# A change to a kernel

A Trainium2 kernel in Tile for eight cores. Each change is traced through the code before it is run; then its result is given, and at the end why.

## The inputs

From the reference program:

~~~python
D_MODEL = 2048
BATCH = 1
SEQ = 512
DEPTH = 2
N_MIXERS = 2
N_SSD_LAYERS = (DEPTH + 1) // 2
N_SB_LAYERS = DEPTH // 2
PLE_DIM = 256
SSD_EXPAND = 2
SSD_D_INNER = SSD_EXPAND * D_MODEL
SSD_HEAD_DIM = 64
SSD_N_HEADS = SSD_D_INNER // SSD_HEAD_DIM
SSD_N_GROUPS = 8
SSD_HEADS_PER_GROUP = SSD_N_HEADS // SSD_N_GROUPS
SSD_D_STATE = 128
SSD_D_CONV = 4
SSD_CHUNK = 128
SSD_CONV_DIM = SSD_D_INNER + 2 * SSD_N_GROUPS * SSD_D_STATE
SSD_IN_DIM = SSD_D_INNER + SSD_CONV_DIM + SSD_N_HEADS
SB_HEAD_DIM = 128
SB_N_HEADS = D_MODEL // SB_HEAD_DIM
SB_WIDTH = SB_N_HEADS * SB_HEAD_DIM
SB_QBLOCK = 128
NORM_EPS = 1e-6
GATED_NORM_EPS = 1e-5
kernel_name = "ssd_stickbreaking_interleaved_ple"
_drawn_inputs = setup_float32
def setup_float32(seed: int = 0) -> dict:
    key = jax.random.key(0)
    ks = jax.random.split(key, 24)
    f32 = jnp.float32
    nrm = lambda k, shape, sc: jax.random.normal(k, shape, f32) * sc
    dt0 = jnp.exp(jax.random.uniform(ks[7], (N_SSD_LAYERS, SSD_N_HEADS), f32)
                  * (math.log(0.1) - math.log(0.001)) + math.log(0.001))
    return {
        "x": nrm(ks[0], (BATCH, SEQ, D_MODEL), 1.0),
        "p": nrm(ks[1], (DEPTH, BATCH, SEQ, PLE_DIM), 1.0),
        "norm_w": 1.0 + nrm(ks[2], (DEPTH, D_MODEL), 0.02),
        "ssd_in_w": nrm(ks[3], (N_SSD_LAYERS, D_MODEL, SSD_IN_DIM), D_MODEL ** -0.5),
        "ssd_conv_w": nrm(ks[4], (N_SSD_LAYERS, SSD_D_CONV, SSD_CONV_DIM), SSD_D_CONV ** -0.5),
        "ssd_conv_b": nrm(ks[5], (N_SSD_LAYERS, SSD_CONV_DIM), 0.02),
        "ssd_dt_bias": dt0 + jnp.log(-jnp.expm1(-dt0)),
        "ssd_a_log": jnp.log(jax.random.uniform(ks[8], (N_SSD_LAYERS, SSD_N_HEADS), f32, 1.0, 16.0)),
        "ssd_d": 1.0 + nrm(ks[9], (N_SSD_LAYERS, SSD_N_HEADS), 0.02),
        "ssd_gnorm_w": 1.0 + nrm(ks[10], (N_SSD_LAYERS, SSD_D_INNER), 0.02),
        "ssd_out_w": nrm(ks[11], (N_SSD_LAYERS, SSD_D_INNER, D_MODEL), SSD_D_INNER ** -0.5),
        "sb_in_w": nrm(ks[12], (N_SB_LAYERS, D_MODEL, 4 * SB_WIDTH), D_MODEL ** -0.5),
        "sb_qn_w": 1.0 + nrm(ks[13], (N_SB_LAYERS, SB_HEAD_DIM), 0.02),
        "sb_kn_w": 1.0 + nrm(ks[14], (N_SB_LAYERS, SB_HEAD_DIM), 0.02),
        "sb_out_w": nrm(ks[15], (N_SB_LAYERS, SB_WIDTH, D_MODEL), SB_WIDTH ** -0.5),
        "ple_norm_w": 1.0 + nrm(ks[16], (DEPTH, D_MODEL), 0.02),
        "ple_gate_w": nrm(ks[17], (DEPTH, D_MODEL, D_MODEL), D_MODEL ** -0.5),
        "ple_proj_w": nrm(ks[18], (DEPTH, PLE_DIM, D_MODEL), 0.5 * PLE_DIM ** -0.5),
    }
def setup_float32(seed=0):
    import zlib
    import numpy as np
    out = dict(_drawn_inputs(seed))
    spreads = {}
    factors = {'ssd_conv_b': 2.789,
     'ssd_d': 5.352,
     'ssd_gnorm_w': 4.082,
     'sb_qn_w': 8.0,
     'sb_kn_w': 8.0,
     'ple_norm_w': 8.0}
    for name, (base, spread) in spreads.items():
        noise = np.random.default_rng([zlib.crc32(name.encode()), seed]).standard_normal(out[name].shape)
        drawn = base * np.exp(spread * noise) if base else spread * noise
        out[name] = __import__('jax').numpy.asarray(drawn.astype(out[name].dtype))
    for name, factor in factors.items():
        out[name] = (out[name] * factor).astype(out[name].dtype)
    return out
def setup_inputs():
    return {k: jnp.asarray(v).astype(jnp.bfloat16) for k, v in setup_float32(0).items()}
~~~

## The kernel

This version passes the check below.

~~~python
from concourse import bass, mybir
from concourse.masks import make_identity
BF = mybir.dt.bfloat16
F32 = mybir.dt.float32
ACT = mybir.ActivationFunctionType
ALU = mybir.AluOpType
GROUPS = [list(range(8))]
NCH = 4
L = 128
D = 2048
KT = 16
EPS = 1e-6
GEPS = 1e-5
def input_shard_spec():
    ax = ("core_a", "core_b", "hbm")
    return {
        "x": (None, None, ax),
        "norm_w": (None, ax),
        "ssd_dt_bias": (None, ax),
        "ssd_a_log": (None, ax),
        "ssd_d": (None, ax),
        "ssd_gnorm_w": (None, ax),
        "ssd_out_w": (None, None, ax),
        "sb_out_w": (None, None, ax),
        "ple_norm_w": (None, ax),
        "ple_gate_w": (None, None, ax),
        "ple_proj_w": (None, None, ax),
    }
def bc_in(ap, n):
    p, m = ap.shape
    return ap.unsqueeze(2).to_broadcast([p, m, n])
def bc_mid(ap, n):
    p, m = ap.shape
    return ap.unsqueeze(1).to_broadcast([p, n, m])
def kernel(tc, ins, outs):
    nc = tc.nc
    ins = {k: v[tuple(slice(None) for _ in v.shape)] for k, v in ins.items()}
    V, S, P, T, SP = nc.vector, nc.scalar, nc.gpsimd, nc.tensor, nc.sync
    pid_sp = nc.sync.partition_id()
    pid_ac = nc.scalar.partition_id()
    x = ins["x"][0]
    in_w = ins["ssd_in_w"][0]
    sb_w = ins["sb_in_w"][0]
    out = outs[0][0]
    P0_cm = tc.tile_pool(name="keep", bufs=1)
    P0 = P0_cm.__enter__()
    work_cm = tc.tile_pool(name="work", bufs=2)
    work = work_cm.__enter__()
    ps_mm_cm = tc.tile_pool(name="psmm", bufs=4, space=bass.MemoryType.PSUM)
    ps_mm = ps_mm_cm.__enter__()
    ps_tp_cm = tc.tile_pool(name="pstp", bufs=2, space=bass.MemoryType.PSUM)
    ps_tp = ps_tp_cm.__enter__()
    ps_sm_cm = tc.tile_pool(name="pssm", bufs=2, space=bass.MemoryType.PSUM)
    ps_sm = ps_sm_cm.__enter__()
    def mm(shape):
        return ps_mm.tile(shape, F32, name="mm", tag="mm")
    def tpp(shape):
        return ps_tp.tile(shape, BF, name="tp", tag="tp")
    def smp(shape):
        return ps_sm.tile(shape, F32, name="sm", tag="sm")
    def f520(nm):
        return work.tile([128, 520], F32, name=nm, tag="f520", bufs=5)
    def b512(nm):
        return work.tile([128, 512], BF, name=nm, tag="b512", bufs=8)
    def f256(nm):
        return work.tile([128, 256], F32, name=nm, tag="f256", bufs=4)
    def b256(nm):
        return work.tile([128, 256], BF, name=nm, tag="b256", bufs=5)
    def heads(ap):
        return ap.rearrange("p (h d) -> p h d", h=8)
    ygat = [P0.tile([128, 8, 4, L], BF, name=f"ygat{c}") for c in range(NCH)]
    agp = [P0.tile([128, 2, 8, 129], F32, name=f"agp{i}") for i in range(2)]
    agat = [agp[c // 2][:, c % 2] for c in range(NCH)]
    bgat = [P0.tile([128, 8, 129], F32, name=f"bgat{c}")[:] for c in range(NCH)]
    ogat = [ygat[c][:, :, 0:2, :] for c in range(NCH)]
    W_out = P0.tile([128, 32, 256], BF, name="W_out")
    W_pr = P0.tile([128, 4, 256], BF, name="W_pr")
    W_g0 = P0.tile([128, KT, 256], BF, name="W_g0")
    W_x = P0.tile([128, KT, 512], BF, name="W_x")
    W_bc = P0.tile([128, 2, KT, 128], BF, name="W_bc")
    W_z = P0.tile([128, KT, 512], BF, name="W_z")
    W_dt = P0.tile([128, KT, 8], BF, name="W_dt")
    W_vg = W_x
    W_qk = [P0.tile([128, 8, 512], BF, name="W_qk0")[:], W_bc[:].rearrange("p a k c -> p (a k c)").rearrange("p (k c) -> p k c", c=512)]
    wz = W_z[:].rearrange("p k c -> p (k c)").rearrange("p (a k c) -> p a k c", a=2, c=256)
    W_so, W_g1 = wz[:, 0], wz[:, 1]
    h = P0.tile([128, NCH, 256], F32, name="h")
    p_sb = h[:].bitcast(BF).rearrange("p c (l f) -> p (c l) f", l=2)
    xs = P0.tile([128, NCH, 256], BF, name="xs")
    pph = P0.tile([128, 2 * NCH, 256], BF, name="pph")
    ident = P0.tile([128, 128], BF, name="ident")
    one_bf = P0.tile([1, 128], BF, name="one_bf")
    qk_w = P0.tile([128, 1], F32, name="qk_w")
    U_bf = P0.tile([128, 128], BF, name="U_bf")
    SL_bf = P0.tile([128, 128], BF, name="SL_bf")
    mats = P0.tile([128, 3, 128], F32, name="mats")
    nhalf = P0.tile([128, 8], F32, name="nhalf")
    halfc = P0.tile([128, 1], F32, name="halfc")
    cols = P0.tile([128, 64], F32, name="cols")
    rows24 = P0.tile([128, 24], F32, name="rows24")
    diagD = P0.tile([128, 4, 128], BF, name="diagD")
    rb = P0.tile([128, 512], F32, name="rb")
    xpre = P0.tile([128, 6, 259], BF, name="xpre")
    dec = [P0.tile([128, 8, 128], BF, name=f"dec{c}") for c in range(NCH)]
    stf = P0.tile([128, 512], F32, name="stf")
    stage = P0.tile([40, 128], BF, name="stage")
    nstage = P0.tile([4, 128], BF, name="nstage")
    srow = P0.tile([1, 24], BF, name="srow")
    dt = P0.tile([128, NCH * 8], F32, name="dt")
    adt = P0.tile([128, NCH * 8], F32, name="adt")
    ex = P0.tile([128, 3, NCH * 8], F32, name="ex")
    dv = P0.tile([128, 4, NCH * 8], F32, name="dv")
    ea = P0.tile([128, 8], F32, name="ea")
    kT = P0.tile([128, 2, 512], BF, name="kT")
    vv = P0.tile([128, NCH, 256], BF, name="vv")
    order_cm = tc.manual_schedule()
    order_cm.__enter__()
    sbv = sb_w.rearrange("(k p) (j c) -> p k j c", p=128, j=4)
    cw, cb = ins["ssd_conv_w"][0], ins["ssd_conv_b"]
    NW0, NW1, PN, GN, CW, CB, QN = 0, 2, 4, 8, 12, 36, 42
    def row(c0, n):
        return stage[c0 - 4:c0 - 4 + n, :]
    def load_x(q):
        return SP.dma_start(
            out=W_x[:, :, q * 256:(q + 1) * 256],
            in_=in_w[:, bass.ds(pid_sp * 512 + 4096 + q * 256, 256)].rearrange("(k p) c -> p k c", p=128),
        )
    SP.dma_start(out=xs[:], in_=x.rearrange("(c p) f -> p c f", p=128))
    S.dma_start(out=nstage[:], in_=ins["norm_w"].rearrange("l (k p) -> (l k) p", p=128))
    P.dma_start(out=srow[:, 0:8], in_=ins["ssd_dt_bias"])
    P.dma_start(out=srow[:, 8:16], in_=ins["ssd_a_log"])
    P.dma_start(out=srow[:, 16:24], in_=ins["ssd_d"])
    SP.dma_start(out=row(PN, 4), in_=ins["ple_norm_w"].rearrange("l (k p) -> (l k) p", p=128))
    SP.dma_start(out=row(GN, 4), in_=ins["ssd_gnorm_w"][0].rearrange("(k p) -> k p", p=128))
    for t in range(4):
        S.dma_start(out=row(CW + 4 * t, 4), in_=cw[t, bass.ds(pid_ac * 512, 512)].rearrange("(k p) -> k p", p=128))
    S.dma_start(out=row(CW + 16, 4), in_=cw[:, bass.ds(pid_ac * 128 + 4096, 128)])
    S.dma_start(out=row(CW + 20, 4), in_=cw[:, bass.ds(pid_ac * 128 + 5120, 128)])
    SP.dma_start(out=row(QN, 1), in_=ins["sb_qn_w"])
    SP.dma_start(out=row(QN + 1, 1), in_=ins["sb_kn_w"])
    SP.dma_start(out=row(CB, 4), in_=cb[0, bass.ds(pid_sp * 512, 512)].rearrange("(k p) -> k p", p=128))
    SP.dma_start(out=row(CB + 4, 1), in_=cb[:, bass.ds(pid_sp * 128 + 4096, 128)])
    SP.dma_start(out=row(CB + 5, 1), in_=cb[:, bass.ds(pid_sp * 128 + 5120, 128)])
    load_x(0)
    def load_rest(after):
        d = SP.dma_start(out=W_dt[:], in_=in_w[:, bass.ds(pid_sp * 8 + 10240, 8)].rearrange("(k p) c -> p k c", p=128))
        tc.add_manual_dep(d.ins, after.ins.name, mybir.DependencyInfo(mybir.DependencyClass.Sync, mybir.DependencyReason.DATA), reason="the gathers go first")
        load_x(1)
        for i in range(2):
            SP.dma_start(out=W_bc[:, i], in_=in_w[:, bass.ds(pid_sp * 128 + 8192 + 1024 * i, 128)].rearrange("(k p) c -> p k c", p=128))
        for q in range(2):
            SP.dma_start(
                out=W_z[:, q * 8:(q + 1) * 8, :],
                in_=in_w[q * 1024:(q + 1) * 1024, bass.ds(pid_sp * 512, 512)].rearrange("(k p) c -> p k c", p=128),
            )
        for q in range(4):
            SP.dma_start(
                out=W_out[:, q * 8:(q + 1) * 8, :],
                in_=ins["ssd_out_w"][0, q * 1024:(q + 1) * 1024, :].rearrange("(k p) c -> p k c", p=128),
            )
        SP.dma_start(out=W_pr[:], in_=ins["ple_proj_w"].rearrange("l (k p) c -> p (l k) c", p=128))
        SP.dma_start(out=p_sb, in_=ins["p"].rearrange("l b (c q) f -> q (l b c) f", q=128))
        for q in range(2):
            SP.dma_start(out=W_g0[:, q * 8:(q + 1) * 8, :], in_=ins["ple_gate_w"][0, q * 1024:(q + 1) * 1024, :].rearrange("(k p) c -> p k c", p=128))
        for j in range(2):
            SP.dma_start(out=W_qk[0][:, :, j * 256:(j + 1) * 256], in_=sbv[:, 0:8, j, bass.ds(pid_sp * 256, 256)])
    def load_vg():
        for j in range(2):
            SP.dma_start(out=W_vg[:, :, j * 256:(j + 1) * 256], in_=sbv[:, :, 2 + j, bass.ds(pid_sp * 256, 256)])
    def load_k():
        for j in range(2):
            SP.dma_start(out=W_qk[1][:, :, j * 256:(j + 1) * 256], in_=sbv[:, 8:16, j, bass.ds(pid_sp * 256, 256)])
    def load_tail():
        for q in range(2):
            SP.dma_start(out=W_so[:, q * 8:(q + 1) * 8, :], in_=ins["sb_out_w"][0, q * 1024:(q + 1) * 1024, :].rearrange("(k p) c -> p k c", p=128))
        for q in range(2):
            SP.dma_start(out=W_g1[:, q * 8:(q + 1) * 8, :], in_=ins["ple_gate_w"][1, q * 1024:(q + 1) * 1024, :].rearrange("(k p) c -> p k c", p=128))
    make_identity(nc, ident[:])
    V.memset(nhalf[:], -0.5)
    V.memset(halfc[:], 0.5)
    V.memset(mats[:], 1.0)
    V.memset(one_bf[:], 1.0)
    P.affine_select(out=mats[:, 0, :], in_=mats[:, 0, :], pattern=[[1, 128]], compare_op=ALU.is_ge, fill=0.0, base=0, channel_multiplier=-1)
    P.affine_select(out=mats[:, 1, :], in_=mats[:, 1, :], pattern=[[-1, 128]], compare_op=ALU.is_gt, fill=0.0, base=0, channel_multiplier=1)
    tps = tpp([128, 4])
    T.transpose(tps[:], nstage[:], ident[0:4, 0:4])
    V.tensor_copy(cols[:, 0:4], tps[:])
    def tapcol(t, j):
        i = CW + (4 * t + j if j < 4 else 16 + 4 * (j - 4) + t)
        return cols[:, i:i + 1]
    cc_cm = tc.collective(
        replica_groups=GROUPS,
        shared_outs=[t[:] for t in (*ygat, *agp)] + bgat,
        sems=7 * NCH,
    )
    cc = cc_cm.__enter__()
    sems = iter(cc.sems)
    def bcast(dst, src, pat):
        sem = next(sems)
        inc = cc.remote_dma_broadcast_einops(dst, src, remote_sem=sem, repeat=pat)
        cc.wait_inc(sem, inc, acquire=[dst])
    def rstd_of(dst, src, n, scale, eps):
        m = work.tile([128, 8], F32, name="rst", tag="rst", bufs=4)
        V.tensor_scalar(m[:, 0:n], src, scale, eps, op0=ALU.mult, op1=ALU.add)
        P.tensor_tensor(out=dst, in0=m[:, 0:n], in1=nhalf[:, 0:n], op=ALU.pow)
    def send_pay(src, sq, wcol):
        pay = work.tile([128, 129], F32, name="pay", tag="pay", bufs=4)
        junk = b256("junk")
        pt = tpp([128, 2, 128])
        for j in range(2):
            T.transpose(pt[:, j, :], src[:, j * 128:(j + 1) * 128], ident[:])
        S.activation(junk[:], sq, ACT.Square, accum_out=pay[:, 128:129])
        last = V.tensor_tensor(pay[:, 0:128].bitcast(BF).rearrange("p (j t) -> p j t", j=2), pt[:], bc_in(cols[:, wcol:wcol + 2], 128), op=ALU.mult)
        return pay, last
    def send(src, sq, wcol, gat):
        pay, last = send_pay(src, sq, wcol)
        bcast(gat, pay[:], "R p f -> S p R f")
        return last
    def recv_rstd(c, gat, scale, eps, nm):
        ssum = work.tile([128, 1], F32, name="ssum", tag="ssum")
        V.tensor_reduce(ssum[:], gat[c][:, :, 128:129].rearrange("p r o -> p (r o)"), axis=mybir.AxisListType.X, op=ALU.add)
        r = work.tile([128, 1], F32, name=nm, tag=nm, bufs=4)
        rstd_of(r[:], ssum[:], 1, scale, eps)
        return r
    def hview(gat, c, kk):
        return gat[c][:, kk // 2, (kk % 2) * 64:(kk % 2) * 64 + 64].bitcast(BF)
    for c in range(NCH):
        last = send(xs[:, c, :], xs[:, c, :], NW0, agat[c])
    load_rest(last)
    V.tensor_copy(U_bf[:], mats[:, 0, :])
    V.tensor_copy(SL_bf[:], mats[:, 1, :])
    V.memset(xpre[:, :, 0:3], 0.0)
    tps = tpp([128, 40])
    T.transpose(tps[:], stage[:], ident[0:40, 0:40])
    V.tensor_copy(cols[:, 4:44], tps[:])
    V.tensor_scalar(qk_w[:], cols[:, QN:QN + 1], cols[:, QN + 1:QN + 2], 128.0 ** -0.5, op0=ALU.mult, op1=ALU.mult)
    rps = smp([128, 24])
    T.matmul(rps[:], lhsT=one_bf[:], rhs=srow[:], start=True, stop=True)
    V.tensor_copy(rows24[:], rps[:])
    for j in range(4):
        P.tensor_tensor(out=diagD[:, j, :].rearrange("p (a d) -> p a d", a=2), in0=ident[:].rearrange("p (a d) -> p a d", a=2), in1=bc_in(rows24[:, 16 + 2 * j:18 + 2 * j], 64), op=ALU.mult)
    rx = []
    def norm_rows(c):
        r = recv_rstd(c, agat, 1.0 / D, EPS, "rx")
        rx.append(r)
        dg = work.tile([128, 129], F32, name="dg", tag="pay", bufs=4)
        V.tensor_scalar(dg[:, 0:128], ident[:], r[:], None, op0=ALU.mult)
        ps = smp([128, 128])
        T.matmul(ps[:], lhsT=mats[:, 2, :], rhs=dg[:, 0:128], start=True, stop=True)
        S.activation(rb[:, c * L:(c + 1) * L], ps[:], ACT.Copy)
    def decays():
        dtp = smp([128, NCH, 8])
        for c in range(NCH):
            for k in range(KT):
                T.matmul(dtp[:, c, :], lhsT=hview(agat, c, k), rhs=W_dt[:, k, :], start=(k == 0), stop=(k == KT - 1))
            V.scalar_tensor_tensor(dv[:, 0, c * 8:(c + 1) * 8], dtp[:, c, :], rx[c][:], rows24[:, 0:8], op0=ALU.mult, op1=ALU.add)
        S.activation(dv[:, 1, :], dv[:, 0, :], ACT.Abs)
        S.activation(dv[:, 2, :], dv[:, 1, :], ACT.Exp, scale=-1.0)
        S.activation(dv[:, 3, :], dv[:, 2, :], ACT.Ln, bias=1.0)
        S.activation(ea[:], rows24[:, 8:16], ACT.Exp)
        V.scalar_tensor_tensor(dt[:], dv[:, 0, :], 0.0, dv[:, 3, :], op0=ALU.max, op1=ALU.add)
        V.scalar_tensor_tensor(adt[:].rearrange("p (c h) -> p c h", c=NCH), dt[:].rearrange("p (c h) -> p c h", c=NCH), -1.0, bc_mid(ea[:], NCH), op0=ALU.mult, op1=ALU.mult)
    def decay_cols():
        exs = smp([128, 3, NCH * 8])
        for i in range(3):
            T.matmul(exs[:, i, :], lhsT=mats[:, i, :], rhs=adt[:], start=True, stop=True)
        S.activation(ex[:], exs[:], ACT.Exp)
    def decay_mat(c):
        rh = f520("rh")[:].bitcast(BF)[:, 0:1024]
        rh3 = heads(rh)
        (V if c % 2 else P).tensor_tensor(out=rh3, in0=bc_mid(U_bf[:], 8), in1=bc_in(adt[:, c * 8:(c + 1) * 8], 128), op=ALU.mult)
        for q in range(2):
            sg = smp([128, 4, 128])
            T.matmul(sg[:], lhsT=SL_bf[:], rhs=rh3[:, q * 4:(q + 1) * 4, :], start=True, stop=True)
            S.activation(dec[c][:, q * 4:(q + 1) * 4, :], sg[:], ACT.Exp)
    xbc = {}
    zs = {}
    accs = {}
    def xproj(hf, j):
        t0 = hf * 256
        if hf not in xbc:
            xbc[hf] = work.tile([128, 6, 256], BF, name="xbc", tag="xbc", bufs=2)
        ps = mm([128, 256])
        for k in range(KT):
            w = W_x[:, k, j * 128:(j + 1) * 128] if j < 4 else W_bc[:, j - 4, k, :]
            T.matmul(ps[:], lhsT=w, rhs=agp[hf][:, :, k // 2, (k % 2) * 64:(k % 2) * 64 + 64].bitcast(BF), start=(k == 0), stop=(k == KT - 1))
        if hf == 1:
            V.tensor_copy(xpre[:, j, 0:3], xpre[:, j, 256:259])
        V.tensor_tensor(xpre[:, j, 3:259], ps[:], rb[:, t0:t0 + 256], op=ALU.mult)
        acc = f256("acc")
        S.activation(acc[:], xpre[:, j, 3:259], ACT.Identity, scale=tapcol(3, j), bias=cols[:, CB + j:CB + j + 1])
        for t in range(3):
            V.scalar_tensor_tensor(acc[:], xpre[:, j, t:t + 256], tapcol(t, j), acc[:], op0=ALU.mult, op1=ALU.add)
        accs[hf, j] = acc
    def silu(hf, j):
        S.activation(xbc[hf][:, j, :], accs[hf, j][:], ACT.Silu)
    def zproj(c):
        ps = mm([128, 512])
        for k in range(KT):
            T.matmul(ps[:], lhsT=hview(agat, c, k), rhs=W_z[:, k, :], start=(k == 0), stop=(k == KT - 1))
        z = b512("z")
        S.activation(z[:], ps[:], ACT.Silu, scale=rx[c][:])
        zs[c] = z
    def embed(lc):
        pp_ = tpp([128, 2, 128])
        for j in range(2):
            T.transpose(pp_[:, j, :], p_sb[:, lc, j * 128:(j + 1) * 128], ident[:])
        pT = b256("pT")
        S.activation(pT[:].rearrange("p (j t) -> p j t", j=2), pp_[:], ACT.Copy)
        yield
        ps = smp([128, 256])
        for j in range(2):
            T.matmul(ps[:], lhsT=pT[:, j * 128:(j + 1) * 128], rhs=W_pr[:, (lc // NCH) * 2 + j, :], start=(j == 0), stop=(j == 1))
        S.activation(pph[:, lc, :], ps[:], ACT.Copy, scale=0.5)
        yield
    stb = {}
    def scan_chunk(c):
        hf, o = c // 2, (c % 2) * 128
        xb = xbc[hf]
        dt_c = dt[:, c * 8:(c + 1) * 8]
        sp = smp([128, 128])
        T.matmul(sp[:], lhsT=xb[:, 4, o:o + 128], rhs=xb[:, 5, o:o + 128], start=True, stop=True)
        pt = tpp([128, 5, 128])
        for j in range(5):
            T.transpose(pt[:, j, :], xb[:, j, o:o + 128], ident[:])
        scm = b256("scm")
        V.tensor_tensor(scm[:, 0:128], sp[:], U_bf[:], op=ALU.mult)
        M = dec[c]
        V.tensor_tensor(M[:], dec[c][:], bc_mid(scm[:, 0:128], 8), op=ALU.mult)
        xdt = b512("xdt")
        V.tensor_tensor(heads(xdt[:]), pt[:, 0:4, :].rearrange("p j (a d) -> p (j a) d", a=2), bc_in(dt_c, 64), op=ALU.mult)
        if c < NCH - 1:
            Bt = b256("Bt")
            S.activation(Bt[:, 0:128], pt[:, 4, :], ACT.Copy)
            xde = b512("xde")
            P.tensor_tensor(out=heads(xde[:]), in0=heads(xdt[:]), in1=bc_in(ex[:, 1, c * 8:(c + 1) * 8], 64), op=ALU.mult)
        yield
        yd = mm([128, 512])
        for j in range(4):
            T.matmul(yd[:, j * 128:(j + 1) * 128], lhsT=xb[:, j, o:o + 128], rhs=diagD[:, j, :], start=(j == 0), stop=False, skip_group_check=True)
        for hh in range(8):
            T.matmul(yd[:, hh * 64:(hh + 1) * 64], lhsT=M[:, hh, :], rhs=xdt[:, hh * 64:(hh + 1) * 64], start=False, stop=(hh == 7), skip_group_check=True)
        y = b512("y")
        if c > 0:
            yo = mm([128, 512])
            T.matmul(yo[:], lhsT=xb[:, 5, o:o + 128], rhs=stb[c][:], start=True, stop=True)
            t1 = f520("t1")[:, 0:512]
            V.tensor_tensor(heads(t1), heads(yo[:]), bc_in(ex[:, 0, c * 8:(c + 1) * 8], 64), op=ALU.mult)
            V.tensor_tensor(t1, t1, yd[:], op=ALU.add)
            V.tensor_tensor(y[:], t1, zs[c][:], op=ALU.mult)
        else:
            V.tensor_tensor(y[:], yd[:], zs[c][:], op=ALU.mult)
        yn = b512("yn")
        gss = work.tile([128, 1], F32, name="gss", tag="gss")
        S.activation(yn[:], y[:], ACT.Square, accum_out=gss[:])
        rg = work.tile([128, 1], F32, name="rg", tag="rg")
        rstd_of(rg[:], gss[:], 1, 1.0 / 512, GEPS)
        V.tensor_scalar(yn[:], y[:], rg[:], None, op0=ALU.mult)
        yield
        if c < NCH - 1:
            if c > 0:
                P.tensor_tensor(out=heads(stf[:]), in0=heads(stf[:]), in1=bc_in(ex[:, 2, c * 8:(c + 1) * 8], 64), op=ALU.mult)
            cs = mm([128, 512])
            T.matmul(cs[:], lhsT=Bt[:, 0:128], rhs=xde[:], start=True, stop=True)
            nb = b512("stb")
            if c == 0:
                S.activation(nb[:], cs[:], ACT.Copy)
                V.tensor_copy(stf[:], cs[:])
            else:
                V.tensor_tensor(stf[:], stf[:], cs[:], op=ALU.add)
                S.activation(nb[:], stf[:], ACT.Copy)
            stb[c + 1] = nb
        yield
        pt2 = tpp([128, 4, 128])
        for j in range(4):
            T.transpose(pt2[:, j, :], yn[:, j * 128:(j + 1) * 128], ident[:])
        yp = b512("yp")[:].rearrange("p (j t) -> p j t", j=4)
        V.tensor_tensor(yp, pt2[:], bc_in(cols[:, GN:GN + 4], 128), op=ALU.mult)
        bcast(ygat[c][:], yp, "R p b t -> S p R b t")
        yield
    def send_h(c, wcol, gat):
        hb = b256("hb")
        V.tensor_copy(hb[:], h[:, c, :])
        yield
        send(hb[:], h[:, c, :], wcol, gat[c])
        yield
    def out_proj0(c):
        ps = mm([128, 256])
        for kk in range(32):
            T.matmul(ps[:], lhsT=ygat[c][:, kk // 4, kk % 4, :], rhs=W_out[:, kk, :], start=(kk == 0), stop=(kk == 31))
        V.tensor_tensor(h[:, c, :], ps[:], xs[:, c, :], op=ALU.add)
        yield from send_h(c, PN, agat)
    def gate(c, layer, W_g):
        rh = recv_rstd(c, agat, 4.0 / D, 4.0 * EPS, "rgate")
        ps = mm([128, 256])
        for kk in range(KT):
            T.matmul(ps[:], lhsT=hview(agat, c, kk), rhs=W_g[:, kk, :], start=(kk == 0), stop=(kk == KT - 1))
        th = f256("th")
        S.activation(th[:], ps[:], ACT.Tanh, scale=rh[:])
        V.scalar_tensor_tensor(th[:], th[:], 1.0, pph[:, layer * NCH + c, :], op0=ALU.add, op1=ALU.mult)
        return th
    def gate0(c):
        th = gate(c, 0, W_g0)
        V.tensor_tensor(h[:, c, :], h[:, c, :], th[:], op=ALU.add)
        yield from send_h(c, NW1, bgat)
    qTs, gsl = {}, {}
    def in_proj1(c):
        r = recv_rstd(c, bgat, 1.0 / D, EPS, "rsb")
        qk = mm([128, 512])
        for kk in range(KT):
            T.matmul(qk[:], lhsT=hview(bgat, c, kk), rhs=W_qk[kk // 8][:, kk % 8, :], start=(kk == 0), stop=(kk == KT - 1))
        ss4 = work.tile([128, 4], F32, name="ss4", tag="ss4")
        junk = b512("junk5")
        for i in range(4):
            S.activation(junk[:, i * 128:(i + 1) * 128], qk[:, i * 128:(i + 1) * 128], ACT.Square, scale=r[:], accum_out=ss4[:, i:i + 1])
        r4 = work.tile([128, 4], F32, name="r4", tag="r4")
        rstd_of(r4[:], ss4[:], 4, 1.0 / 128, EPS)
        V.tensor_scalar(r4[:], r4[:], r[:], None, op0=ALU.mult)
        qkn = b512("qkn")
        V.tensor_tensor(qkn[:].rearrange("p (i d) -> p i d", i=4), qk[:].rearrange("p (i d) -> p i d", i=4), bc_in(r4[:], 128), op=ALU.mult)
        yield
        vg = mm([128, 512])
        for kk in range(KT):
            T.matmul(vg[:], lhsT=hview(bgat, c, kk), rhs=W_vg[:, kk, :], start=(kk == 0), stop=(kk == KT - 1))
        S.activation(vv[:, c, :], vg[:, 0:256], ACT.Copy, scale=r[:])
        gs = f256("gs")
        S.activation(gs[:], vg[:, 256:512], ACT.Silu, scale=r[:])
        gsl[c] = gs
        yield
        pt = tpp([128, 4, 128])
        for i in range(4):
            T.transpose(pt[:, i, :], qkn[:, i * 128:(i + 1) * 128], ident[:])
        qT = b256("qT")
        V.tensor_scalar(qT[:].rearrange("p (i t) -> p i t", i=2), pt[:, 0:2, :], qk_w[:], None, op0=ALU.mult)
        V.tensor_copy(kT[:, :, c * L:(c + 1) * L], pt[:, 2:4, :])
        qTs[c] = qT
        yield
    def attend(c):
        Wd = (c + 1) * L
        po = smp([128, 256])
        atts = []
        for hd in range(2):
            sc = mm([128, 512])
            T.matmul(sc[:, 0:Wd], lhsT=qTs[c][:, hd * 128:(hd + 1) * 128], rhs=kT[:, hd, 0:Wd], start=True, stop=True)
            th = f520("ath")
            S.activation(th[:, 0:Wd], sc[:, 0:Wd], ACT.Tanh, scale=0.5)
            P.affine_select(out=th[:, Wd - 128:Wd], in_=th[:, Wd - 128:Wd], pattern=[[-1, 128]], compare_op=ALU.is_gt, fill=-1.0, base=0, channel_multiplier=1)
            om = f520("om")
            V.tensor_scalar(om[:, 0:Wd], th[:, 0:Wd], -1.0, 1.0, op0=ALU.mult, op1=ALU.add)
            V.memset(om[:, Wd:Wd + 1], 1.0)
            V.tensor_tensor_scan(om[:, 0:Wd][:, ::-1], om[:, 0:Wd][:, ::-1], halfc[:].to_broadcast([128, Wd]), 1.0, op0=ALU.mult, op1=ALU.mult)
            att = b512("att")
            V.scalar_tensor_tensor(att[:, 0:Wd], th[:, 0:Wd], 1.0, om[:, 1:Wd + 1], op0=ALU.add, op1=ALU.mult)
            atts.append(att)
        yield
        aTs = []
        for hd in range(2):
            pt = tpp([128, 4, 128])
            for b in range(c + 1):
                T.transpose(pt[:, b, :], atts[hd][:, b * 128:(b + 1) * 128], ident[:])
            aT = b512("aT")[:].rearrange("p (b t) -> p b t", b=4)
            S.activation(aT[:, 0:c + 1, :], pt[:, 0:c + 1, :], ACT.Copy, scale=0.5)
            aTs.append(aT)
            yield
        for hd in range(2):
            for b in range(c + 1):
                T.matmul(po[:, hd * 128:(hd + 1) * 128], lhsT=aTs[hd][:, b, :], rhs=vv[:, b, hd * 128:(hd + 1) * 128], start=(b == 0), stop=(b == c))
        og = b256("og")
        V.tensor_tensor(og[:], po[:], gsl[c][:], op=ALU.mult)
        yield
        pt = tpp([128, 2, 128])
        for j in range(2):
            T.transpose(pt[:, j, :], og[:, j * 128:(j + 1) * 128], ident[:])
        op_ = b256("opay")[:].rearrange("p (j t) -> p j t", j=2)
        V.tensor_copy(op_, pt[:])
        bcast(ogat[c], op_, "R p b t -> S p R b t")
        yield
    def out_proj1(c):
        ps = mm([128, 256])
        for kk in range(KT):
            T.matmul(ps[:], lhsT=ogat[c][:, kk // 2, kk % 2, :], rhs=W_so[:, kk, :], start=(kk == 0), stop=(kk == KT - 1))
        V.tensor_tensor(h[:, c, :], h[:, c, :], ps[:], op=ALU.add)
        yield from send_h(c, PN + 2, agat)
    def gate1(c):
        th = gate(c, 1, W_g1)
        fp = work.tile([128, 129], F32, name="fp", tag="pay", bufs=4)[:, 0:128]
        V.tensor_tensor(fp.bitcast(BF), h[:, c, :], th[:], op=ALU.add)
        dst = bgat[c][:, :, 0:128]
        bcast(dst, fp, "R p f -> S p R f")
        SP.dma_start(out=out[c * L:(c + 1) * L, :].rearrange("p (r f) -> p r f", r=8), in_=dst.bitcast(BF))
        yield
    def xz(hf, j):
        xproj(hf, j)
        silu(hf, j)
    sc = [None] * NCH
    o0, g0, i1, at, o1, g1 = ([f(c) for c in range(NCH)] for f in (out_proj0, gate0, in_proj1, attend, out_proj1, gate1))
    em = [embed(lc) for lc in range(2 * NCH)]
    def start_scan(c):
        sc[c] = scan_chunk(c)
        next(sc[c])
    norm_rows(0)
    norm_rows(1)
    xproj(0, 0)
    xproj(0, 1)
    norm_rows(2)
    norm_rows(3)
    decays()
    xproj(0, 2)
    decay_cols()
    decay_mat(0)
    decay_mat(1)
    xproj(0, 3)
    decay_mat(2)
    decay_mat(3)
    for j in range(4):
        silu(0, j)
    xz(0, 4)
    xz(0, 5)
    zproj(0)
    start_scan(0)
    start_scan(1)
    zproj(1)
    next(sc[0])
    next(sc[0])
    xz(1, 0)
    next(sc[1])
    next(sc[1])
    xz(1, 1)
    next(sc[0])
    xz(1, 2)
    next(sc[1])
    xz(1, 3)
    load_vg()
    xz(1, 4)
    xz(1, 5)
    load_k()
    for lc in range(2 * NCH):
        next(em[lc])
        if lc:
            next(em[lc - 1])
    next(em[7])
    next(o0[0])
    zproj(2)
    next(o0[0])
    start_scan(2)
    start_scan(3)
    next(o0[1])
    next(sc[2])
    next(sc[2])
    next(o0[1])
    zproj(3)
    load_tail()
    next(g0[0])
    next(sc[3])
    next(sc[3])
    next(sc[2])
    next(g0[0])
    next(g0[1])
    next(sc[3])
    next(g0[1])
    next(i1[0])
    next(i1[0])
    next(o0[2])
    next(i1[0])
    next(o0[2])
    next(at[0])
    next(o0[3])
    next(o0[3])
    next(i1[1])
    next(at[0])
    next(at[0])
    next(g0[2])
    next(at[0])
    next(i1[1])
    next(at[0])
    next(g0[2])
    next(g0[3])
    next(i1[1])
    next(g0[3])
    next(i1[2])
    next(at[1])
    next(i1[2])
    next(at[1])
    next(at[1])
    next(i1[3])
    next(at[1])
    next(i1[2])
    next(at[1])
    next(at[2])
    next(i1[3])
    next(i1[3])
    next(at[3])
    next(o1[0])
    next(o1[0])
    next(at[2])
    next(at[2])
    next(o1[1])
    next(at[2])
    next(o1[1])
    next(at[3])
    next(at[3])
    next(at[2])
    next(at[3])
    next(g1[0])
    next(at[3])
    next(g1[1])
    next(o1[2])
    next(o1[2])
    next(o1[3])
    next(o1[3])
    next(g1[2])
    next(g1[3])
    order_cm.__exit__(None, None, None)
    cc_cm.__exit__(None, None, None)
    for cm in (ps_sm_cm, ps_tp_cm, ps_mm_cm, work_cm, P0_cm):
        cm.__exit__(None, None, None)
~~~

## The check

Each version is built for the chip and then run in the instruction-level simulator with its race detector on. The run must end, and the outputs must be finite and agree with the reference within bounds. A version can fail by a data race, a semaphore race, a deadlock, NaN or inf, wrong values, a read of memory that it has not written, or a refusal by the build. The simulator fills memory that was never written with NaN and refuses most reads of bytes that still belong to an earlier tile. Tile gives a tile its slot at its first write; tiles of one tag take their slots in the order in which the code first writes them, while other ready work may be reordered; a deadlock over slots is found when the kernel is built. The race detector takes semaphore waits and drains, with what follows from them, as order. Queue order serves between TensorE's matmuls and transposes, except in the row-tile case below; on another engine it does not order a compute instruction's write after an earlier compute instruction's read, whatever the distance. It also counts as data races, when nothing orders them, two engines on one PSUM bank and 32-partition quadrant, reads included; two matmuls from different row tiles of one tiling mode into one bank and quadrant; and two Pool instructions in which different Q7 cores both read or both write the same 16 partitions, the cores being counted from each operand's start partition. A wait on an engine's compute instruction covers its earlier compute instructions. Most reads of SBUF or PSUM bytes last written under another tensor's name are refused, padding included.

## Change 1, to the kernel above

~~~diff
--- before.py
+++ after.py
@@ -59,11 +59,11 @@
     def smp(shape):
         return ps_sm.tile(shape, F32, name="sm", tag="sm")
     def f520(nm):
-        return work.tile([128, 520], F32, name=nm, tag="f520", bufs=5)
+        return work.tile([128, 520], F32, name=nm, tag="f520", bufs=8)
     def b512(nm):
         return work.tile([128, 512], BF, name=nm, tag="b512", bufs=8)
     def f256(nm):
-        return work.tile([128, 256], F32, name=nm, tag="f256", bufs=4)
+        return work.tile([128, 256], F32, name=nm, tag="f256", bufs=6)
     def b256(nm):
         return work.tile([128, 256], BF, name=nm, tag="b256", bufs=5)
     def heads(ap):
@@ -95,13 +95,14 @@
     SL_bf = P0.tile([128, 128], BF, name="SL_bf")
     mats = P0.tile([128, 3, 128], F32, name="mats")
     nhalf = P0.tile([128, 8], F32, name="nhalf")
+    pad = P0.tile([128, 1], F32, name="pad")
     halfc = P0.tile([128, 1], F32, name="halfc")
     cols = P0.tile([128, 64], F32, name="cols")
     rows24 = P0.tile([128, 24], F32, name="rows24")
     diagD = P0.tile([128, 4, 128], BF, name="diagD")
     rb = P0.tile([128, 512], F32, name="rb")
     xpre = P0.tile([128, 6, 259], BF, name="xpre")
-    dec = [P0.tile([128, 8, 128], BF, name=f"dec{c}") for c in range(NCH)]
+    dec = [heads(f520("dec")[:].bitcast(BF)[:, 0:1024]) for c in range(NCH)]
     stf = P0.tile([128, 512], F32, name="stf")
     stage = P0.tile([40, 128], BF, name="stage")
     nstage = P0.tile([4, 128], BF, name="nstage")
@@ -130,6 +131,8 @@
     P.dma_start(out=srow[:, 0:8], in_=ins["ssd_dt_bias"])
     P.dma_start(out=srow[:, 8:16], in_=ins["ssd_a_log"])
     P.dma_start(out=srow[:, 16:24], in_=ins["ssd_d"])
+    load_x(0)
+    SP.dma_start(out=W_dt[:], in_=in_w[:, bass.ds(pid_sp * 8 + 10240, 8)].rearrange("(k p) c -> p k c", p=128))
     SP.dma_start(out=row(PN, 4), in_=ins["ple_norm_w"].rearrange("l (k p) -> (l k) p", p=128))
     SP.dma_start(out=row(GN, 4), in_=ins["ssd_gnorm_w"][0].rearrange("(k p) -> k p", p=128))
     for t in range(4):
@@ -141,11 +144,9 @@
     SP.dma_start(out=row(CB, 4), in_=cb[0, bass.ds(pid_sp * 512, 512)].rearrange("(k p) -> k p", p=128))
     SP.dma_start(out=row(CB + 4, 1), in_=cb[:, bass.ds(pid_sp * 128 + 4096, 128)])
     SP.dma_start(out=row(CB + 5, 1), in_=cb[:, bass.ds(pid_sp * 128 + 5120, 128)])
-    load_x(0)
     def load_rest(after):
-        d = SP.dma_start(out=W_dt[:], in_=in_w[:, bass.ds(pid_sp * 8 + 10240, 8)].rearrange("(k p) c -> p k c", p=128))
+        d = load_x(1)
         tc.add_manual_dep(d.ins, after.ins.name, mybir.DependencyInfo(mybir.DependencyClass.Sync, mybir.DependencyReason.DATA), reason="the gathers go first")
-        load_x(1)
         for i in range(2):
             SP.dma_start(out=W_bc[:, i], in_=in_w[:, bass.ds(pid_sp * 128 + 8192 + 1024 * i, 128)].rearrange("(k p) c -> p k c", p=128))
         for q in range(2):
@@ -203,19 +204,17 @@
         m = work.tile([128, 8], F32, name="rst", tag="rst", bufs=4)
         V.tensor_scalar(m[:, 0:n], src, scale, eps, op0=ALU.mult, op1=ALU.add)
         P.tensor_tensor(out=dst, in0=m[:, 0:n], in1=nhalf[:, 0:n], op=ALU.pow)
-    def send_pay(src, sq, wcol):
+    def send_sq(sq):
         pay = work.tile([128, 129], F32, name="pay", tag="pay", bufs=4)
         junk = b256("junk")
+        S.activation(junk[:], sq, ACT.Square, accum_out=pay[:, 128:129])
+        return pay
+    def send_rows(pay, src, wcol, gat):
         pt = tpp([128, 2, 128])
         for j in range(2):
             T.transpose(pt[:, j, :], src[:, j * 128:(j + 1) * 128], ident[:])
-        S.activation(junk[:], sq, ACT.Square, accum_out=pay[:, 128:129])
-        last = V.tensor_tensor(pay[:, 0:128].bitcast(BF).rearrange("p (j t) -> p j t", j=2), pt[:], bc_in(cols[:, wcol:wcol + 2], 128), op=ALU.mult)
-        return pay, last
-    def send(src, sq, wcol, gat):
-        pay, last = send_pay(src, sq, wcol)
+        V.tensor_tensor(pay[:, 0:128].bitcast(BF).rearrange("p (j t) -> p j t", j=2), pt[:], bc_in(cols[:, wcol:wcol + 2], 128), op=ALU.mult)
         bcast(gat, pay[:], "R p f -> S p R f")
-        return last
     def recv_rstd(c, gat, scale, eps, nm):
         ssum = work.tile([128, 1], F32, name="ssum", tag="ssum")
         V.tensor_reduce(ssum[:], gat[c][:, :, 128:129].rearrange("p r o -> p (r o)"), axis=mybir.AxisListType.X, op=ALU.add)
@@ -225,20 +224,21 @@
     def hview(gat, c, kk):
         return gat[c][:, kk // 2, (kk % 2) * 64:(kk % 2) * 64 + 64].bitcast(BF)
     for c in range(NCH):
-        last = send(xs[:, c, :], xs[:, c, :], NW0, agat[c])
-    load_rest(last)
-    V.tensor_copy(U_bf[:], mats[:, 0, :])
-    V.tensor_copy(SL_bf[:], mats[:, 1, :])
-    V.memset(xpre[:, :, 0:3], 0.0)
-    tps = tpp([128, 40])
-    T.transpose(tps[:], stage[:], ident[0:40, 0:40])
-    V.tensor_copy(cols[:, 4:44], tps[:])
-    V.tensor_scalar(qk_w[:], cols[:, QN:QN + 1], cols[:, QN + 1:QN + 2], 128.0 ** -0.5, op0=ALU.mult, op1=ALU.mult)
-    rps = smp([128, 24])
-    T.matmul(rps[:], lhsT=one_bf[:], rhs=srow[:], start=True, stop=True)
-    V.tensor_copy(rows24[:], rps[:])
-    for j in range(4):
-        P.tensor_tensor(out=diagD[:, j, :].rearrange("p (a d) -> p a d", a=2), in0=ident[:].rearrange("p (a d) -> p a d", a=2), in1=bc_in(rows24[:, 16 + 2 * j:18 + 2 * j], 64), op=ALU.mult)
+        send_rows(send_sq(xs[:, c, :]), xs[:, c, :], NW0, agat[c])
+    load_rest(P.memset(pad[:], 0.0))
+    def setup_cols():
+        V.tensor_copy(U_bf[:], mats[:, 0, :])
+        V.tensor_copy(SL_bf[:], mats[:, 1, :])
+        V.memset(xpre[:, :, 0:3], 0.0)
+        tps = tpp([128, 40])
+        T.transpose(tps[:], stage[:], ident[0:40, 0:40])
+        V.tensor_copy(cols[:, 4:44], tps[:])
+        V.tensor_scalar(qk_w[:], cols[:, QN:QN + 1], cols[:, QN + 1:QN + 2], 128.0 ** -0.5, op0=ALU.mult, op1=ALU.mult)
+        rps = smp([128, 24])
+        T.matmul(rps[:], lhsT=one_bf[:], rhs=srow[:], start=True, stop=True)
+        V.tensor_copy(rows24[:], rps[:])
+        for j in range(4):
+            P.tensor_tensor(out=diagD[:, j, :].rearrange("p (a d) -> p a d", a=2), in0=ident[:].rearrange("p (a d) -> p a d", a=2), in1=bc_in(rows24[:, 16 + 2 * j:18 + 2 * j], 64), op=ALU.mult)
     rx = []
     def norm_rows(c):
         r = recv_rstd(c, agat, 1.0 / D, EPS, "rx")
@@ -268,7 +268,7 @@
     def decay_mat(c):
         rh = f520("rh")[:].bitcast(BF)[:, 0:1024]
         rh3 = heads(rh)
-        (V if c % 2 else P).tensor_tensor(out=rh3, in0=bc_mid(U_bf[:], 8), in1=bc_in(adt[:, c * 8:(c + 1) * 8], 128), op=ALU.mult)
+        P.tensor_tensor(out=rh3, in0=bc_mid(U_bf[:], 8), in1=bc_in(adt[:, c * 8:(c + 1) * 8], 128), op=ALU.mult)
         for q in range(2):
             sg = smp([128, 4, 128])
             T.matmul(sg[:], lhsT=SL_bf[:], rhs=rh3[:, q * 4:(q + 1) * 4, :], start=True, stop=True)
@@ -284,6 +284,10 @@
         for k in range(KT):
             w = W_x[:, k, j * 128:(j + 1) * 128] if j < 4 else W_bc[:, j - 4, k, :]
             T.matmul(ps[:], lhsT=w, rhs=agp[hf][:, :, k // 2, (k % 2) * 64:(k % 2) * 64 + 64].bitcast(BF), start=(k == 0), stop=(k == KT - 1))
+        accs[hf, j] = ps
+    def conv(hf, j):
+        t0 = hf * 256
+        ps = accs[hf, j]
         if hf == 1:
             V.tensor_copy(xpre[:, j, 0:3], xpre[:, j, 256:259])
         V.tensor_tensor(xpre[:, j, 3:259], ps[:], rb[:, t0:t0 + 256], op=ALU.mult)
@@ -326,7 +330,7 @@
         scm = b256("scm")
         V.tensor_tensor(scm[:, 0:128], sp[:], U_bf[:], op=ALU.mult)
         M = dec[c]
-        V.tensor_tensor(M[:], dec[c][:], bc_mid(scm[:, 0:128], 8), op=ALU.mult)
+        V.tensor_tensor(M, dec[c], bc_mid(scm[:, 0:128], 8), op=ALU.mult)
         xdt = b512("xdt")
         V.tensor_tensor(heads(xdt[:]), pt[:, 0:4, :].rearrange("p j (a d) -> p (j a) d", a=2), bc_in(dt_c, 64), op=ALU.mult)
         if c < NCH - 1:
@@ -353,9 +357,6 @@
         yn = b512("yn")
         gss = work.tile([128, 1], F32, name="gss", tag="gss")
         S.activation(yn[:], y[:], ACT.Square, accum_out=gss[:])
-        rg = work.tile([128, 1], F32, name="rg", tag="rg")
-        rstd_of(rg[:], gss[:], 1, 1.0 / 512, GEPS)
-        V.tensor_scalar(yn[:], y[:], rg[:], None, op0=ALU.mult)
         yield
         if c < NCH - 1:
             if c > 0:
@@ -371,6 +372,11 @@
                 S.activation(nb[:], stf[:], ACT.Copy)
             stb[c + 1] = nb
         yield
+        rg = work.tile([128, 1], F32, name="rg", tag="rg")
+        rstd_of(rg[:], gss[:], 1, 1.0 / 512, GEPS)
+        yield
+        V.tensor_scalar(yn[:], y[:], rg[:], None, op0=ALU.mult)
+        yield
         pt2 = tpp([128, 4, 128])
         for j in range(4):
             T.transpose(pt2[:, j, :], yn[:, j * 128:(j + 1) * 128], ident[:])
@@ -381,8 +387,9 @@
     def send_h(c, wcol, gat):
         hb = b256("hb")
         V.tensor_copy(hb[:], h[:, c, :])
-        yield
-        send(hb[:], h[:, c, :], wcol, gat[c])
+        pay = send_sq(h[:, c, :])
+        yield
+        send_rows(pay, hb[:], wcol, gat[c])
         yield
     def out_proj0(c):
         ps = mm([128, 256])
@@ -390,17 +397,18 @@
             T.matmul(ps[:], lhsT=ygat[c][:, kk // 4, kk % 4, :], rhs=W_out[:, kk, :], start=(kk == 0), stop=(kk == 31))
         V.tensor_tensor(h[:, c, :], ps[:], xs[:, c, :], op=ALU.add)
         yield from send_h(c, PN, agat)
-    def gate(c, layer, W_g):
+    def gate(c, W_g):
         rh = recv_rstd(c, agat, 4.0 / D, 4.0 * EPS, "rgate")
         ps = mm([128, 256])
         for kk in range(KT):
             T.matmul(ps[:], lhsT=hview(agat, c, kk), rhs=W_g[:, kk, :], start=(kk == 0), stop=(kk == KT - 1))
         th = f256("th")
         S.activation(th[:], ps[:], ACT.Tanh, scale=rh[:])
-        V.scalar_tensor_tensor(th[:], th[:], 1.0, pph[:, layer * NCH + c, :], op0=ALU.add, op1=ALU.mult)
         return th
     def gate0(c):
-        th = gate(c, 0, W_g0)
+        th = gate(c, W_g0)
+        yield
+        V.scalar_tensor_tensor(th[:], th[:], 1.0, pph[:, c, :], op0=ALU.add, op1=ALU.mult)
         V.tensor_tensor(h[:, c, :], h[:, c, :], th[:], op=ALU.add)
         yield from send_h(c, NW1, bgat)
     qTs, gsl = {}, {}
@@ -413,15 +421,16 @@
         junk = b512("junk5")
         for i in range(4):
             S.activation(junk[:, i * 128:(i + 1) * 128], qk[:, i * 128:(i + 1) * 128], ACT.Square, scale=r[:], accum_out=ss4[:, i:i + 1])
+        yield
+        vg = mm([128, 512])
+        for kk in range(KT):
+            T.matmul(vg[:], lhsT=hview(bgat, c, kk), rhs=W_vg[:, kk, :], start=(kk == 0), stop=(kk == KT - 1))
         r4 = work.tile([128, 4], F32, name="r4", tag="r4")
         rstd_of(r4[:], ss4[:], 4, 1.0 / 128, EPS)
+        yield
         V.tensor_scalar(r4[:], r4[:], r[:], None, op0=ALU.mult)
         qkn = b512("qkn")
         V.tensor_tensor(qkn[:].rearrange("p (i d) -> p i d", i=4), qk[:].rearrange("p (i d) -> p i d", i=4), bc_in(r4[:], 128), op=ALU.mult)
-        yield
-        vg = mm([128, 512])
-        for kk in range(KT):
-            T.matmul(vg[:], lhsT=hview(bgat, c, kk), rhs=W_vg[:, kk, :], start=(kk == 0), stop=(kk == KT - 1))
         S.activation(vv[:, c, :], vg[:, 0:256], ACT.Copy, scale=r[:])
         gs = f256("gs")
         S.activation(gs[:], vg[:, 256:512], ACT.Silu, scale=r[:])
@@ -437,23 +446,25 @@
         yield
     def attend(c):
         Wd = (c + 1) * L
-        po = smp([128, 256])
-        atts = []
+        ths, atts, aTs = [], [], []
         for hd in range(2):
             sc = mm([128, 512])
             T.matmul(sc[:, 0:Wd], lhsT=qTs[c][:, hd * 128:(hd + 1) * 128], rhs=kT[:, hd, 0:Wd], start=True, stop=True)
             th = f520("ath")
             S.activation(th[:, 0:Wd], sc[:, 0:Wd], ACT.Tanh, scale=0.5)
             P.affine_select(out=th[:, Wd - 128:Wd], in_=th[:, Wd - 128:Wd], pattern=[[-1, 128]], compare_op=ALU.is_gt, fill=-1.0, base=0, channel_multiplier=1)
+            ths.append(th)
+        yield
+        for hd in range(2):
+            th = ths[hd]
             om = f520("om")
+            V.memset(om[:, Wd:Wd + 1], 1.0)
             V.tensor_scalar(om[:, 0:Wd], th[:, 0:Wd], -1.0, 1.0, op0=ALU.mult, op1=ALU.add)
-            V.memset(om[:, Wd:Wd + 1], 1.0)
             V.tensor_tensor_scan(om[:, 0:Wd][:, ::-1], om[:, 0:Wd][:, ::-1], halfc[:].to_broadcast([128, Wd]), 1.0, op0=ALU.mult, op1=ALU.mult)
             att = b512("att")
             V.scalar_tensor_tensor(att[:, 0:Wd], th[:, 0:Wd], 1.0, om[:, 1:Wd + 1], op0=ALU.add, op1=ALU.mult)
             atts.append(att)
-        yield
-        aTs = []
+            yield
         for hd in range(2):
             pt = tpp([128, 4, 128])
             for b in range(c + 1):
@@ -462,6 +473,7 @@
             S.activation(aT[:, 0:c + 1, :], pt[:, 0:c + 1, :], ACT.Copy, scale=0.5)
             aTs.append(aT)
             yield
+        po = smp([128, 256])
         for hd in range(2):
             for b in range(c + 1):
                 T.matmul(po[:, hd * 128:(hd + 1) * 128], lhsT=aTs[hd][:, b, :], rhs=vv[:, b, hd * 128:(hd + 1) * 128], start=(b == 0), stop=(b == c))
@@ -482,134 +494,88 @@
         V.tensor_tensor(h[:, c, :], h[:, c, :], ps[:], op=ALU.add)
         yield from send_h(c, PN + 2, agat)
     def gate1(c):
-        th = gate(c, 1, W_g1)
+        th = gate(c, W_g1)
+        yield
+        V.scalar_tensor_tensor(th[:], th[:], 1.0, pph[:, NCH + c, :], op0=ALU.add, op1=ALU.mult)
         fp = work.tile([128, 129], F32, name="fp", tag="pay", bufs=4)[:, 0:128]
         V.tensor_tensor(fp.bitcast(BF), h[:, c, :], th[:], op=ALU.add)
         dst = bgat[c][:, :, 0:128]
         bcast(dst, fp, "R p f -> S p R f")
         SP.dma_start(out=out[c * L:(c + 1) * L, :].rearrange("p (r f) -> p r f", r=8), in_=dst.bitcast(BF))
         yield
-    def xz(hf, j):
-        xproj(hf, j)
-        silu(hf, j)
-    sc = [None] * NCH
     o0, g0, i1, at, o1, g1 = ([f(c) for c in range(NCH)] for f in (out_proj0, gate0, in_proj1, attend, out_proj1, gate1))
     em = [embed(lc) for lc in range(2 * NCH)]
-    def start_scan(c):
-        sc[c] = scan_chunk(c)
-        next(sc[c])
-    norm_rows(0)
-    norm_rows(1)
+    sc = {}
+    def run(order):
+        for step in order.split():
+            name, c = step[:2], int(step[2])
+            if name == "sc" and c not in sc:
+                sc[c] = scan_chunk(c)
+            next({"sc": sc, "o0": o0, "g0": g0, "i1": i1, "at": at, "o1": o1, "g1": g1, "em": em}[name][c])
     xproj(0, 0)
+    for c in range(NCH):
+        norm_rows(c)
     xproj(0, 1)
-    norm_rows(2)
-    norm_rows(3)
+    setup_cols()
     decays()
+    conv(0, 0)
     xproj(0, 2)
     decay_cols()
     decay_mat(0)
+    conv(0, 1)
+    xproj(0, 3)
     decay_mat(1)
-    xproj(0, 3)
+    conv(0, 2)
+    xproj(0, 4)
     decay_mat(2)
+    conv(0, 3)
+    xproj(0, 5)
     decay_mat(3)
-    for j in range(4):
+    conv(0, 4)
+    conv(0, 5)
+    for j in range(6):
         silu(0, j)
-    xz(0, 4)
-    xz(0, 5)
     zproj(0)
-    start_scan(0)
-    start_scan(1)
+    run("sc0 sc1")
     zproj(1)
-    next(sc[0])
-    next(sc[0])
-    xz(1, 0)
-    next(sc[1])
-    next(sc[1])
-    xz(1, 1)
-    next(sc[0])
-    xz(1, 2)
-    next(sc[1])
-    xz(1, 3)
+    run("sc0 sc0")
+    xproj(1, 0)
+    run("sc0")
+    conv(1, 0)
+    run("sc1 sc1 sc0")
+    xproj(1, 1)
+    run("sc1 sc0")
+    conv(1, 1)
+    silu(1, 0)
+    run("sc1")
+    xproj(1, 2)
+    run("sc1")
+    conv(1, 2)
+    silu(1, 1)
+    xproj(1, 3)
     load_vg()
-    xz(1, 4)
-    xz(1, 5)
+    conv(1, 3)
+    silu(1, 2)
+    run("em0 em1 em0 em1")
+    xproj(1, 4)
+    conv(1, 4)
+    silu(1, 3)
+    run("em2 em3 em2 em3")
+    xproj(1, 5)
     load_k()
-    for lc in range(2 * NCH):
-        next(em[lc])
-        if lc:
-            next(em[lc - 1])
-    next(em[7])
-    next(o0[0])
+    conv(1, 5)
+    silu(1, 4)
+    run("em4 em5 em4 em5 o00")
+    silu(1, 5)
+    run("em6 em7 em6 em7")
     zproj(2)
-    next(o0[0])
-    start_scan(2)
-    start_scan(3)
-    next(o0[1])
-    next(sc[2])
-    next(sc[2])
-    next(o0[1])
+    run("o00 sc2 o01 sc2 sc2 sc2 o01 sc3")
     zproj(3)
     load_tail()
-    next(g0[0])
-    next(sc[3])
-    next(sc[3])
-    next(sc[2])
-    next(g0[0])
-    next(g0[1])
-    next(sc[3])
-    next(g0[1])
-    next(i1[0])
-    next(i1[0])
-    next(o0[2])
-    next(i1[0])
-    next(o0[2])
-    next(at[0])
-    next(o0[3])
-    next(o0[3])
-    next(i1[1])
-    next(at[0])
-    next(at[0])
-    next(g0[2])
-    next(at[0])
-    next(i1[1])
-    next(at[0])
-    next(g0[2])
-    next(g0[3])
-    next(i1[1])
-    next(g0[3])
-    next(i1[2])
-    next(at[1])
-    next(i1[2])
-    next(at[1])
-    next(at[1])
-    next(i1[3])
-    next(at[1])
-    next(i1[2])
-    next(at[1])
-    next(at[2])
-    next(i1[3])
-    next(i1[3])
-    next(at[3])
-    next(o1[0])
-    next(o1[0])
-    next(at[2])
-    next(at[2])
-    next(o1[1])
-    next(at[2])
-    next(o1[1])
-    next(at[3])
-    next(at[3])
-    next(at[2])
-    next(at[3])
-    next(g1[0])
-    next(at[3])
-    next(g1[1])
-    next(o1[2])
-    next(o1[2])
-    next(o1[3])
-    next(o1[3])
-    next(g1[2])
-    next(g1[3])
+    run("sc2 g00 sc3 sc3 sc3 sc2 g00 g01 g00 sc3 g01 sc3")
+    run("i10 g01 i10 o02 i10 i10 o02 at0 o03 at0 at0 g02 o03 at0 at0 g02 i11 g02 at0 g03 at0 i11 g03 g03 i11")
+    run("i12 i11 at1 i12 at1 at1 i12 i13 i12 at1 at1 at2 i13 at1 at1 at2 at2 i13 i13 at3")
+    run("o10 at2 at2 at3 at2 o10 at3 o11 at2 at3 at3 o11 g10 at3 g10 at3 g11 g11 o12 o12 o13 o13 g12 g12 g13 g13")
     order_cm.__exit__(None, None, None)
     cc_cm.__exit__(None, None, None)
     for cm in (ps_sm_cm, ps_tp_cm, ps_mm_cm, work_cm, P0_cm):
~~~

### Trace

1. The diff, in its order.
- `f520` 5→8 slots, `f256` 4→6. New `pad` [128,1]. `dec` becomes four `f520` tiles viewed as bf16 [128,8,128].
- `load_x(0)` and the `W_dt` load move up. `load_rest` now starts at `load_x(1)`, held by a dependency on `P.memset(pad)`.
- `send` splits into `send_sq` (pay column 128) and `send_rows` (transpose, pay columns 0:128, broadcast).
- The column setup becomes `setup_cols()`, called later. `decay_mat` always uses Pool.
- `xproj` splits into the matmuls and `conv`, so its `mm` tile lives longer.
- `scan_chunk` gets six segments, `gate0` three, `gate1` two, `in_proj1` four, `attend` seven. `send_h` squares before its yield. `po`'s `tile()` call comes later.
- The tail order is rewritten through `run`.

2. Space. P0 bytes per partition: ygat 32768, agp 16512, bgat 16512, W_out 16384, W_pr 2048, W_g0 8192, W_x 16384, W_bc 8192, W_z 16384, W_dt 256, W_qk0 8192, h 4096, xs 2048, pph 4096, make 152064. The rest (constants 3976, rb 2048, xpre 3108, stf 2048, stage to ea 1744, kT and vv 4096, pad 4) brings 169088. Work: f520 16640, b512 8192, f256 6144, b256 2560, pay 2064, rst 128, small columns 136, xbc 6144, which is 42008. The sum is 211096. Rounding tiles up to 32 bytes adds about 808, giving 211904. The Trainium skill's SBUF page leaves about 208 KiB. Net growth is 6240+2048+32−8192=128 bytes. It fits.

3. Do the `dec` views hold their slots? The `tile()` calls come early, but a slot is given at first write: rh0, dec0, rh1, dec1, rh2, dec2, rh3, dec3. That is eight tiles for eight slots with no wait even if no rh were released. The next is t1 of chunk 1, after rh0's matmuls. dec2 and dec3 live until the yd matmuls of scans 2 and 3; the first `ath` comes after both. Two `S.activation` writes cover all eight heads before M reads them. 1024 bf16 fit in 1040.

4. Does the later `setup_cols` leave a reader of unwritten bytes? The x sends read `cols[:, 0:2]`, written from `nstage` beforehand. `norm_rows` needs `ident`, `mats[:, 2]` and agat only. `xproj(0, 0)` and `xproj(0, 1)` need W_x and agp only. `setup_cols()` precedes `decays()` (rows24), `conv(0, 0)` (taps, bias, `xpre[:, :, 0:3]`) and `decay_mat` (U_bf, SL_bf). All are written first.

5. Can the held `mm` tiles block on 4 slots? xproj(0,0) and xproj(0,1) are live, conv(0,0) frees one, xproj(0,2) takes one, and so on: at most two. In the second half each conv precedes the next xproj; sc1's yd and yo come after `conv(1, 0)`. Later, qk lives from i1 segment 1 to 3: with qk0 and vg0 the o02 product is the third; with qk2 the two scores of at1 make three before vg2; with qk3 the two scores of at2 make three. Never above four.

6. `f256`: conv(0,0) to conv(0,5) write six accumulators before the first silu, against six slots; the six silus follow before another. Later gs (i1 segment 3 to attend segment 6) and th reach about four.

7. `b512`, 8 slots. After zproj(1): z0, xdt0, xde0, xdt1, xde1, z1. y0 is the seventh and yn0 an eighth at most; yd has by then released xdt0. stb1: xdt1, xde1, z1, y0, yn0 are live, so six. y1 and yn1 come when xdt1 and stb1 are done. stb2 lives to sc2 segment 2 beside z2, xdt2, xde2, y2, yn2. In attention two att, two aT, qkn and junk5 make six. No cycle.

8. `b256`, 5 slots, and `pay`, 4. hb now spans a yield with its pay. Worst b256: hb0, pT6, pT7, or Bt2, hb1, junk. Pays written but unsent never exceed two. dg waits for the first broadcasts, which need nothing later. gss, rg, ss4 and r4 have two slots each, and each older tile's last read precedes the third write: i13 starts after i12's segment 3, for example.

9. Do the counts of `run` match the segments? sc0: 1, 2, 1, 1, 1 = six; sc1 six; sc2 1+3+1+1; sc3 1+3+1+1. g0c three each (g01's third lies in the next string), i1c four each, at0 to at3 seven each, o1c two, g1c two, em two. No generator is exhausted and no step is dropped.

10. Producers before consumers: sc1 segment 2 follows stb1; sc2 segment 2 follows stb2; sc3 segment 2 follows stb3. silu(1,5) precedes sc2. g0c follows the second o0c, i1c follows the third g0c, at c follows the fourth i1c, o1c follows the seventh at c, g1c follows the second o1c. So each receive lies after its send in one order shared by all cores, and no queue waits on something behind itself.

11. `p_sb` aliases h: o00 now runs before em6 and em7. h chunk 0 holds p rows lc 0 and 1, read by em0 and em1 already; em6 and em7 read chunk 3, written only by o03. No row is clobbered.

12. Weight reuse: `load_vg` follows `xproj(1, 3)`, the last j<4; `load_k` follows `xproj(1, 5)`; `load_tail` follows `zproj(3)`. Tile orders these write-after-read pairs on the SBUF tiles.

13. Could a remote write meet an unfinished read? agat[0]'s second fill comes from o00, which needs ygat[0] from every core, sent after that core's zproj(0), xproj(0, 0..5) and decays fed yn0. For chunk 2, xproj(1, j), zproj(2) and then sc2 segment 6 come before o02. agat's third fill follows attend on every core, which needs gate0. bgat's second follows in_proj1 on every core through attend. ogat over ygat follows out_proj0 through bgat. The broadcasts stay 28 for 28 semaphores.

14. Engine rules. The Pool product in `decay_mat` takes SBUF operands only, all from partition 0, so each Q7 core stays on its own 16 partitions. Conv reads one PSUM operand on VectorE. The om memset touches column Wd, outside 0:Wd, at most 512 of 520. Pay's two writers touch disjoint columns and the broadcast reads both after them. The pad memset has no reader and only gates `load_x(1)`; Pool's earlier work needs xs, nstage and constants, loaded without that gate.

15. Weighing. No fault was found. The riskiest new access is `dec` in the shared `f520` tag, closed by eight first writes on `bufs=8`; next are the six accumulators on `bufs=6`, closed by `for j in range(6): silu(0, j)`. The space margin of about 1 KiB and the internals of the collective's waits leave some doubt. The forecast is a pass.

Verdict before the run: it passes the check (chance of passing: 84 in 100).

### Result

The version passed the check.

## Why change 1 passed

A near version deadlocked:

~~~text
concourse.bass_interp.DeadlockException: Deadlock detected!
Tile acc_551 (needed by I-552, InstActivation from kernel.py::295) is waiting for a slot of tag 'f256' of pool 'work' (bufs=4); all of that tag's slots are held by acc_422, acc_458, acc_489, acc_520.
If the tiles on a line above must be live at the same time, raise bufs= for their tag or give some of them another tag.
Core 0, ins I-553, InstTensorScalarPtr from kernel.py::297 deadlocked waiting for instruction I-552, InstActivation from kernel.py::295 to complete in instruction I-553
[cut]
~~~

From that version to this one (the hunks that bear on the fault; 3 others are left out):

~~~diff
--- before.py
+++ after.py
@@ -60,9 +60,9 @@
         return ps_sm.tile(shape, F32, name="sm", tag="sm")
     def f520(nm):
-        return work.tile([128, 520], F32, name=nm, tag="f520", bufs=5)
+        return work.tile([128, 520], F32, name=nm, tag="f520", bufs=8)
     def b512(nm):
         return work.tile([128, 512], BF, name=nm, tag="b512", bufs=8)
     def f256(nm):
-        return work.tile([128, 256], F32, name=nm, tag="f256", bufs=4)
+        return work.tile([128, 256], F32, name=nm, tag="f256", bufs=6)
     def b256(nm):
         return work.tile([128, 256], BF, name=nm, tag="b256", bufs=5)
~~~

The place most likely to break is the first half's convolutions. Each `conv(0, j)` makes a tile with `acc = f256("acc")`. Its last reader is `silu(0, j)`, and all six silus now stand in `for j in range(6):` after `conv(0, 5)`. `order_cm` keeps that order, so six accumulators must be live together. `tag="f256", bufs=6` gives exactly six, and each silu then frees one before `conv(1, 0)`.

The near version still had `bufs=4`. Its message names acc_551 waiting for a slot held by acc_422, acc_458, acc_489 and acc_520, that is, the fifth accumulator behind the first four. I-552 is the `ACT.Identity` activation that first writes acc_551, and I-553 is its first tap on VectorE. The silus that would free a slot come later on ScalarE than I-552, so the wait never ends.

The rule comes from the message and the code: under a fixed order, where the readers that would free a slot come later on the engine whose write waits for it, a tag needs as many slots as the largest number of its tiles that lie between first write and last reader at one time. In the original kernel four slots were enough: `silu` ran for j 0 to 3 before `xz(0, 4)`, and each `xz` paired its convolution with its silu. The near version was caught while building, so it gave no program; this version's behaviour on a chip was not run.

The trace in hindsight. The forecast was right. Step 6 decided it: six accumulators before the first silu, against six slots, and the near version's message shows the fifth of them waiting when there are four slots. Step 15 ranked this place second, after `dec`.

Two sentences say too much, without touching the result. Step 4 says that `norm_rows` needs `ident`, `mats[:, 2]` and agat only, but it also reads `nhalf` through `rstd_of`, which is set early. Step 11 says that h chunk 3 is written only by o03, but `gate0(3)` and `out_proj1(3)` write it too, later. Recounted: 169088 + 42008 = 211096, plus 808 of rounding makes 211904, which leaves about 900 of about 212,800; 28 broadcasts meet 28 semaphores; every generator's steps in `run` match its yields.

Two places rested on estimates: "reach about four" in step 6, where the printed order gives two at most, and step 8's list of `b256` tiles, which leaves out `scm`, `qT`, `og` and `opay`. The pass settles the slot doubts and the doubt about space.

To carry over. When a kernel with a fixed order is regrouped so that several producers run before their consumers, count the tiles of the tag live between the first producer and the first consumer and compare that with `bufs`. Here six `acc` tiles needed six `f256` slots.
